# A change to a kernel

A Trainium2 kernel in Tile. Each change is traced through the code before it is run; then its result is given, and at the end why.

## The inputs

From the reference program:

~~~python
D_MODEL = 1024
BATCH = 1
SEQ = 1024
DEPTH = 1
CHUNK = 64
CONV_WIDTH = D_MODEL
CONV_GROUPS = 16
CONV_K = 3
LRU_WIDTH = D_MODEL
LRU_HEADS = 16
LRU_HEAD_DIM = LRU_WIDTH // LRU_HEADS
LRU_CONV_K = 4
LRU_C = 8.0
D_FF = ((-(-8 * D_MODEL // 3)) + 255) // 256 * 256
RMS_EPS = 1e-6
IN_WIDTHS = (CONV_WIDTH, CONV_WIDTH, CONV_WIDTH, LRU_WIDTH, LRU_WIDTH, D_MODEL, D_MODEL)
IN_TOTAL = sum(IN_WIDTHS)
SPLIT_POINTS = tuple(int(v) for v in np.cumsum(IN_WIDTHS)[:-1])
kernel_name = "hybrid_shortconv_rglru_gated_merge"
_drawn_inputs = setup_inputs
def setup_inputs(seed: int = 0) -> dict:
    key = jax.random.key(seed)
    ks = jax.random.split(key, 24)
    f32 = jnp.float32
    nrm = lambda k, shape, fan_in: jax.random.normal(k, shape, f32) * (fan_in ** -0.5)
    x = jax.random.normal(ks[0], (BATCH, SEQ, D_MODEL), f32)
    ln1_g = 1.0 + 0.02 * jax.random.normal(ks[1], (DEPTH, D_MODEL), f32)
    w_in = nrm(ks[2], (DEPTH, D_MODEL, IN_TOTAL), D_MODEL)
    conv_a_w = nrm(ks[3], (DEPTH, CONV_K, CONV_WIDTH), CONV_K)
    conv_b_w = nrm(ks[4], (DEPTH, LRU_CONV_K, LRU_WIDTH), LRU_CONV_K)
    conv_b_b = 0.02 * jax.random.normal(ks[5], (DEPTH, LRU_WIDTH), f32)
    lru_wa = nrm(ks[6], (DEPTH, LRU_HEADS, LRU_HEAD_DIM, LRU_HEAD_DIM), LRU_HEAD_DIM)
    lru_ba = 0.02 * jax.random.normal(ks[7], (DEPTH, LRU_WIDTH), f32)
    lru_wx = nrm(ks[8], (DEPTH, LRU_HEADS, LRU_HEAD_DIM, LRU_HEAD_DIM), LRU_HEAD_DIM)
    lru_bx = 0.02 * jax.random.normal(ks[9], (DEPTH, LRU_WIDTH), f32)
    u = jax.random.uniform(ks[10], (DEPTH, LRU_WIDTH), f32, 0.9, 0.999)
    s = u ** (1.0 / LRU_C)
    lru_lambda = jnp.log(s) - jnp.log1p(-s)
    w_out_a = nrm(ks[11], (DEPTH, CONV_WIDTH, D_MODEL), CONV_WIDTH)
    w_out_b = nrm(ks[12], (DEPTH, LRU_WIDTH, D_MODEL), LRU_WIDTH)
    gate_bias = 0.02 * jax.random.normal(ks[13], (DEPTH, 2, D_MODEL), f32)
    w_o = nrm(ks[14], (DEPTH, D_MODEL, D_MODEL), D_MODEL)
    ln2_g = 1.0 + 0.02 * jax.random.normal(ks[15], (DEPTH, D_MODEL), f32)
    w_ffn_gate = nrm(ks[16], (DEPTH, D_MODEL, D_FF), D_MODEL)
    w_ffn_up = nrm(ks[17], (DEPTH, D_MODEL, D_FF), D_MODEL)
    w_ffn_down = nrm(ks[18], (DEPTH, D_FF, D_MODEL), D_FF)
    final_g = 1.0 + 0.02 * jax.random.normal(ks[19], (D_MODEL,), f32)
    return {"x": x, "ln1_g": ln1_g, "w_in": w_in, "conv_a_w": conv_a_w,
            "conv_b_w": conv_b_w, "conv_b_b": conv_b_b, "lru_wa": lru_wa,
            "lru_ba": lru_ba, "lru_wx": lru_wx, "lru_bx": lru_bx,
            "lru_lambda": lru_lambda, "w_out_a": w_out_a, "w_out_b": w_out_b,
            "gate_bias": gate_bias, "w_o": w_o, "ln2_g": ln2_g,
            "w_ffn_gate": w_ffn_gate, "w_ffn_up": w_ffn_up,
            "w_ffn_down": w_ffn_down, "final_g": final_g}
def setup_inputs(seed=0):
    import zlib
    import numpy as np
    out = dict(_drawn_inputs(seed))
    spreads = {}
    factors = {'ln1_g': 2.743,
     'lru_ba': 59.662,
     'lru_bx': 54.703,
     'gate_bias': 8.0,
     'ln2_g': 12.072,
     'final_g': 8.047,
     'conv_b_b': 4.791}
    for name, (base, spread) in spreads.items():
        noise = np.random.default_rng([zlib.crc32(name.encode()), seed]).standard_normal(out[name].shape)
        drawn = base * np.exp(spread * noise) if base else spread * noise
        out[name] = __import__('jax').numpy.asarray(drawn.astype(out[name].dtype))
    for name, factor in factors.items():
        out[name] = (out[name] * factor).astype(out[name].dtype)
    return out
~~~

## The kernel

This version passes the check below.

~~~python
from contextlib import ExitStack
import concourse.bass as bass
import concourse.tile as tile
from concourse import mybir
from concourse._compat import with_exitstack
F32 = mybir.dt.float32
F32R = mybir.dt.float32r
AF = mybir.ActivationFunctionType
ALU = mybir.AluOpType
P = 128
T = 1024
D = 1024
KT = D // P
HN = 512
NFF = 22
EPS = 1e-6
GROUPS = (5, 5, 5, 4, 3)
V_CA, V_CB, V_CBB, V_BA, V_BX, V_LAM = 0, 24, 56, 64, 72, 80
V_GA, V_GB, V_G1, V_G2, V_GF = 88, 96, 104, 112, 120
NV = 128
C_B, C_C, C_X, C_XB, C_G, C_GA, C_GB = 0, 8, 16, 24, 32, 40, 48
@with_exitstack
def trunk(ctx: ExitStack, tc: tile.TileContext, xT, w_in, w_oa, w_ob, w_o, w_g, w_u, w_d, lru, vec, out):
    nc = tc.nc
    cp = ctx.enter_context(tc.tile_pool(name="cp", bufs=1))
    pa = ctx.enter_context(tc.tile_pool(name="pa", bufs=32))
    pt = ctx.enter_context(tc.tile_pool(name="pt", bufs=11))
    pw = ctx.enter_context(tc.tile_pool(name="pw", bufs=2))
    dr = ctx.enter_context(tc.tile_pool(name="dr", bufs=1, space=bass.MemoryType.DRAM))
    pp = ctx.enter_context(tc.tile_pool(name="pp", bufs=4, space=bass.MemoryType.PSUM))
    cnt = [0]
    def nm(s):
        cnt[0] += 1
        return f"{s}{cnt[0]}"
    def at(s):
        return pa.tile([P, T], F32R, tag="a", name=nm(s))
    def tt(s, dt=F32):
        return pt.tile([P, T], dt, tag="t", name=nm(s))
    def ps():
        return pp.tile([P, T], F32, tag="ps", name=nm("ps"))
    sc = cp.tile([P, NV], F32, name="sc")
    nc.gpsimd.dma_start(sc, vec)
    ones = cp.tile([P, P], F32R, name="ones")
    nc.vector.memset(ones.bitcast(F32), 1.0)
    epst = cp.tile([P, 1], F32, name="epst")
    nc.vector.memset(epst, EPS)
    def col(base, c):
        return sc[:, base + c : base + c + 1]
    def split(src, hi, lo):
        nc.scalar.activation(hi, src, AF.Copy)
        nc.vector.tensor_sub(lo, src, hi.bitcast(F32))
    def load_w(ap, n, dma=None):
        raw = pw.tile([P, n], F32, tag="raw", name=nm("raw"), bufs=3)
        hi = pw.tile([P, n], F32R, tag="whi", name=nm("whi"))
        lo = pw.tile([P, n], F32R, tag="wlo", name=nm("wlo"))
        nc.sync.dma_start(raw, ap)
        split(raw, hi, lo)
        return hi, lo
    def mm_k(pst, w, act, k, kw, start, stop, halves=(0, 1)):
        whi, wlo = w
        ahi, alo = act
        ws = slice(kw * P, (kw + 1) * P)
        for n, (l, r) in enumerate(((wlo, ahi), (whi, alo), (whi, ahi))):
            for h in halves:
                hs = slice(h * HN, (h + 1) * HN)
                nc.tensor.matmul(
                    pst[:, hs], lhsT=l[:, ws], rhs=r[:, hs],
                    start=start and n == 0, stop=stop and n == 2,
                )
    def mm(pst, w, acts):
        n = len(acts)
        for k in range(n):
            mm_k(pst, w, acts[k], k, k, k == 0, k == n - 1)
    def win(c):
        return w_in[c].rearrange("p k m -> p (k m)")
    lam = sc[:, V_LAM : V_LAM + 8]
    sp = cp.tile([P, 8], F32, name="sp")
    e1 = cp.tile([P, 8], F32, name="e1")
    e2 = cp.tile([P, 8], F32, name="e2")
    e3 = cp.tile([P, 8], F32, name="e3")
    cpos = cp.tile([P, 8], F32, name="cpos")
    cneg = cp.tile([P, 8], F32, name="cneg")
    nc.scalar.activation(e1, lam, AF.Abs)
    nc.scalar.activation(e1, e1, AF.Exp, scale=-1.0)
    nc.vector.tensor_scalar(e2, e1, 2.0, None, op0=ALU.add)
    nc.vector.reciprocal(e2, e2)
    nc.vector.tensor_mul(e1, e1, e2)
    nc.vector.tensor_mul(e2, e1, e1)
    nc.vector.tensor_scalar(e3, e2, 2.0 / 17, 2.0 / 15, op0=ALU.mult, op1=ALU.add)
    for d in (13, 11, 9, 7, 5, 3, 1):
        nc.vector.tensor_mul(e3, e3, e2)
        nc.vector.tensor_scalar(e3, e3, 2.0 / d, None, op0=ALU.add)
    nc.vector.tensor_mul(e3, e3, e1)
    nc.vector.tensor_scalar(sp, lam, -1.0, 0.0, op0=ALU.mult, op1=ALU.max)
    nc.vector.tensor_add(sp, sp, e3)
    nc.vector.tensor_scalar(cpos, sp, 8.0, None, op0=ALU.mult)
    nc.vector.tensor_scalar(cneg, sp, -8.0, None, op0=ALU.mult)
    def sum_sq(srcs_done, src, S):
        if srcs_done == 0:
            nc.scalar.activation(S, src, AF.Square)
        else:
            q = tt("sq")
            nc.scalar.activation(q, src, AF.Square)
            nc.gpsimd.tensor_add(S, S, q)
    def rstd(S, R):
        shi, slo = tt("shi", F32R), tt("slo", F32R)
        split(S, shi, slo)
        pst = ps()
        for n, s in enumerate((slo, shi)):
            for h in range(2):
                hs = slice(h * HN, (h + 1) * HN)
                nc.tensor.matmul(pst[:, hs], lhsT=ones, rhs=s[:, hs], start=n == 0, stop=n == 1)
        v, y = tt("v"), tt("y")
        nc.vector.tensor_scalar(v, pst, 1.0 / D, EPS, op0=ALU.mult, op1=ALU.add)
        nc.scalar.activation(y, v, AF.Sqrt)
        nc.vector.reciprocal(R, y)
        nc.vector.tensor_mul(v, v, R)
        nc.vector.scalar_tensor_tensor(v, v, -0.5, R, op0=ALU.mult, op1=ALU.mult)
        nc.vector.scalar_tensor_tensor(R, v, 1.5, R, op0=ALU.add, op1=ALU.mult)
    R = cp.tile([P, T], F32, name="R")
    order = [C_XB + 0, C_XB + 1, C_G + 0]
    S = tt("S")
    h1 = []
    first_w = []
    raws = []
    for c in range(KT):
        xt = tt("x")
        nc.sync.dma_start(xt, xT[c * P : (c + 1) * P, :])
        hi, lo = at("h"), at("h")
        nc.scalar.activation(hi, xt, AF.Copy, scale=col(V_G1, c))
        nc.vector.scalar_tensor_tensor(lo, xt, col(V_G1, c), hi.bitcast(F32), op0=ALU.mult, op1=ALU.subtract)
        h1.append((hi, lo))
        sum_sq(c, xt, S)
        if c < 3:
            raws.append(win(order[c]))
            if c < 2:
                first_w.append(load_w(raws[c], D))
    def conv_taps(u, src, base, nk):
        for k in range(nk - 1):
            sh = nk - 1 - k
            nc.vector.scalar_tensor_tensor(
                u[:, sh:], src[:, : T - sh], base(k), u[:, sh:], op0=ALU.mult, op1=ALU.add
            )
    yB = [None] * KT
    us = [None] * KT
    gel = [None] * KT
    def ev_xb(c):
        def f(p):
            xb, u = tt("xb"), tt("u")
            nc.vector.tensor_mul(xb, p, R)
            nc.scalar.activation(u, xb, AF.Identity, scale=col(V_CB + 24, c), bias=col(V_CBB, c))
            conv_taps(u, xb, lambda k: col(V_CB + 8 * k, c), 4)
            uh, ul = tt("uh", F32R), tt("ul", F32R)
            split(u, uh, ul)
            us[c] = (u, uh, ul)
        return f
    def ev_g(c):
        def f(p):
            g = tt("g")
            nc.vector.tensor_mul(g, p, R)
            nc.scalar.activation(g, g, AF.Gelu_apprx_tanh)
            gel[c] = g
            lru_tail(c)
        return f
    hs_ = [None] * KT
    def lru_core(c, pr, pi):
        u, uh, ul = us[c]
        r, i, a, w = tt("r"), tt("i"), tt("aa"), tt("w")
        nc.scalar.activation(r, pr, AF.Sigmoid, bias=col(V_BA, c))
        nc.scalar.activation(i, pi, AF.Sigmoid, bias=col(V_BX, c))
        nc.gpsimd.tensor_mul(i, i, u)
        nc.scalar.activation(a, r, AF.Exp, scale=cneg[:, c : c + 1])
        nc.scalar.activation(r, r, AF.Tanh, scale=cpos[:, c : c + 1])
        nc.scalar.activation(w, a, AF.Square)
        nc.vector.scalar_tensor_tensor(w, w, 1.0, r, op0=ALU.add, op1=ALU.mult)
        nc.scalar.activation(w, w, AF.Sqrt)
        nc.vector.tensor_mul(w, w, i)
        nc.vector.tensor_tensor_scan(r, a, w, 0.0, op0=ALU.mult, op1=ALU.add)
        hs_[c] = r
    def lru_tail(c):
        if hs_[c] is None or gel[c] is None:
            return
        g = gel[c]
        nc.vector.tensor_mul(g, hs_[c], g)
        hi, lo = at("yb"), at("yb")
        split(g, hi, lo)
        yB[c] = (hi, lo)
    def gates(c, w):
        _, uh, ul = us[c]
        pr, pi = ps(), ps()
        for g, pst in ((0, pr), (1, pi)):
            mm_k(pst, w, (uh, ul), 0, g, True, True)
        lru_core(c, pr, pi)
        lru_tail(c)
    items = []
    def proj(c, ev):
        def f(w):
            p = ps()
            mm(p, w, h1)
            ev(p)
        items.append((win(c), D, f))
    def gate_item(c):
        items.append((lru[c].rearrange("p g m -> p (g m)"), 2 * P, lambda w, c=c: gates(c, w)))
    def first(ws):
        pss = [ps() for _ in range(3)]
        for k in range(KT):
            for p, w in zip(pss, ws):
                mm_k(p, w, h1[k], k, k, k == 0, k == KT - 1)
        rstd(S, R)
        ev_xb(0)(pss[0])
        ev_xb(1)(pss[1])
        ev_g(0)(pss[2])
    first_w.append(load_w(raws[2], D))
    gate_item(0)
    for c in range(2, KT):
        proj(C_XB + c, ev_xb(c))
        proj(C_G + c - 1, ev_g(c - 1))
        gate_item(c - 1)
    proj(C_G + KT - 1, ev_g(KT - 1))
    gate_item(KT - 1)
    dsa = [dr.tile([P, T], F32, name=f"dsa{c}") for c in range(KT)]
    dmb = [dr.tile([P, T], F32, name=f"dmb{c}") for c in range(KT)]
    sgB = [None] * KT
    def ev_gate(m, base, keep):
        def f(p):
            g = tt("sg")
            nc.vector.tensor_mul(g, p, R)
            nc.scalar.activation(g, g, AF.Sigmoid, bias=col(base, m))
            if keep:
                sgB[m] = g
            else:
                nc.gpsimd.dma_start(dsa[m], g)
        return f
    def outb(m):
        def f(w):
            p = ps()
            mm(p, w, yB)
            g = sgB[m]
            nc.vector.tensor_mul(g, g, p)
            nc.gpsimd.dma_start(dmb[m], g)
        items.append((w_ob[m].rearrange("p k m -> p (k m)"), D, f))
    for m in range(KT):
        proj(C_GB + m, ev_gate(m, V_GB, True))
        proj(C_GA + m, ev_gate(m, V_GA, False))
        outb(m)
    yA = [None] * KT
    cxs = [None] * KT
    rr = [None]
    def ev_c(c):
        def f(p):
            if rr[0] is None:
                rr[0] = tt("rr")
                nc.vector.tensor_mul(rr[0], R, R)
            t = tt("c")
            nc.vector.tensor_mul(t, p, rr[0])
            cxs[c] = t
        return f
    def ev_x(c):
        def f(p):
            t = cxs[c]
            nc.vector.tensor_mul(t, t, p)
            cv = tt("cv")
            nc.scalar.activation(cv, t, AF.Copy, scale=col(V_CA + 16, c))
            conv_taps(cv, t, lambda k: col(V_CA + 8 * k, c), 3)
            cxs[c] = cv
        return f
    def ev_b(c):
        def f(p):
            b = tt("b")
            nc.vector.tensor_mul(b, p, R)
            nc.vector.tensor_mul(b, b, cxs[c])
            hi, lo = at("ya"), at("ya")
            split(b, hi, lo)
            yA[c] = (hi, lo)
        return f
    for c in range(KT):
        proj(C_C + c, ev_c(c))
        proj(C_X + c, ev_x(c))
        proj(C_B + c, ev_b(c))
    mg = [None] * KT
    def outa(m):
        def f(w):
            s, b = tt("s"), tt("mb")
            nc.gpsimd.dma_start(s, dsa[m])
            nc.gpsimd.dma_start(b, dmb[m])
            p = ps()
            mm(p, w, yA)
            nc.vector.tensor_mul(s, s, p)
            nc.vector.tensor_add(s, s, b)
            hi, lo = at("mg"), at("mg")
            split(s, hi, lo)
            mg[m] = (hi, lo)
        items.append((w_oa[m].rearrange("p k m -> p (k m)"), D, f))
    for m in range(KT):
        outa(m)
    x2 = [None] * KT
    h2 = [None] * KT
    s2 = [None]
    def wo(m):
        def f(w):
            x = tt("x2")
            nc.gpsimd.dma_start(x, xT[m * P : (m + 1) * P, :])
            p = ps()
            mm(p, w, mg)
            nc.vector.tensor_add(x, x, p)
            x2[m] = x
            hi, lo = at("h2"), at("h2")
            nc.scalar.activation(hi, x, AF.Copy, scale=col(V_G2, m))
            nc.vector.scalar_tensor_tensor(lo, x, col(V_G2, m), hi.bitcast(F32), op0=ALU.mult, op1=ALU.subtract)
            h2[m] = (hi, lo)
            if m == 0:
                s2[0] = tt("S2")
            sum_sq(m, x, s2[0])
        items.append((w_o[m].rearrange("p k m -> p (k m)"), D, f))
    for m in range(KT):
        wo(m)
    mids = [None] * NFF
    gs = [None]
    def ff_g(j):
        def f(w):
            p = ps()
            mm(p, w, h2)
            if j == 0:
                rstd(s2[0], R)
            g = tt("fg")
            nc.vector.tensor_mul(g, p, R)
            nc.scalar.activation(g, g, AF.Silu)
            gs[0] = g
        items.append((w_g[j].rearrange("p k m -> p (k m)"), D, f))
    def ff_u(j):
        def f(w):
            p = ps()
            mm(p, w, h2)
            g = gs[0]
            u = tt("fu")
            nc.vector.tensor_mul(u, p, R)
            nc.vector.tensor_mul(u, u, g)
            hi, lo = at("m"), at("m")
            split(u, hi, lo)
            mids[j] = (hi, lo)
        items.append((w_u[j].rearrange("p k m -> p (k m)"), D, f))
    def down(j0, n):
        for m in range(KT):
            def f(w, m=m):
                p = ps()
                mm(p, w, mids[j0 : j0 + n])
                nc.vector.tensor_add(x2[m], x2[m], p)
            items.append((w_d[m][:, j0 : j0 + n, :].rearrange("p k m -> p (k m)"), n * P, f))
    S3 = [None]
    def down_last(j0, n):
        for m in range(KT):
            def f(w, m=m):
                p = ps()
                mm(p, w, mids[j0 : j0 + n])
                nc.vector.tensor_add(x2[m], x2[m], p)
                if m == 0:
                    S3[0] = tt("S3")
                sum_sq(m, x2[m], S3[0])
            items.append((w_d[m][:, j0 : j0 + n, :].rearrange("p k m -> p (k m)"), n * P, f))
    ends = []
    j0 = 0
    for n in GROUPS:
        ends.append((j0, n))
        j0 += n
    gi = 0
    for j in range(NFF):
        ff_g(j)
        ff_u(j)
        if gi < len(ends) - 1:
            b, n = ends[gi]
            if (gi < len(ends) - 2 and j == b + n) or j == NFF - 1:
                down(b, n)
                gi += 1
    down_last(*ends[-1])
    AHEAD = 2
    loaded = {}
    def ensure(i):
        if i < len(items) and i not in loaded:
            loaded[i] = load_w(items[i][0], items[i][1])
    first(first_w)
    ensure(0)
    for i in range(len(items)):
        for d in range(AHEAD):
            ensure(i + d)
        items[i][2](loaded.pop(i))
    rstd(S3[0], R)
    for m in range(KT):
        nc.vector.scalar_tensor_tensor(x2[m], x2[m], col(V_GF, m), R, op0=ALU.mult, op1=ALU.mult)
        nc.sync.dma_start(out[m * P : (m + 1) * P, :], x2[m])
def kernel(x, ln1_g, w_in, conv_a_w, conv_b_w, conv_b_b, lru_wa, lru_ba, lru_wx, lru_bx, lru_lambda,
           w_out_a, w_out_b, gate_bias, w_o, ln2_g, w_ffn_gate, w_ffn_up, w_ffn_down, final_g):
    import numpy as np
    import concourse.bacc as bacc
    from concourse.bass_utils import run_bass_kernel_spmd
    def cols(a):
        a = np.asarray(a)
        return a.reshape(-1, KT, P).transpose(2, 0, 1).reshape(P, -1)
    def chunks(w):
        w = np.asarray(w)
        k, n = w.shape
        return np.ascontiguousarray(w.reshape(k // P, P, n // P, P).transpose(2, 1, 0, 3))
    vec = np.concatenate(
        [cols(a) for a in (conv_a_w[0], conv_b_w[0], conv_b_b[0], lru_ba[0], lru_bx[0], lru_lambda[0],
                           gate_bias[0], ln1_g[0], ln2_g[0], final_g)], axis=1)
    wa, wx = np.asarray(lru_wa)[0], np.asarray(lru_wx)[0]
    lru = np.zeros((KT, P, 2, P), wa.dtype)
    for c in range(KT):
        for g, w in enumerate((wa, wx)):
            lru[c, :64, g, :64] = w[2 * c]
            lru[c, 64:, g, 64:] = w[2 * c + 1]
    arrays = {
        "xT": np.ascontiguousarray(np.asarray(x)[0].T),
        "w_in": chunks(w_in[0]),
        "w_oa": chunks(w_out_a[0]),
        "w_ob": chunks(w_out_b[0]),
        "w_o": chunks(w_o[0]),
        "w_g": chunks(w_ffn_gate[0]),
        "w_u": chunks(w_ffn_up[0]),
        "w_d": chunks(w_ffn_down[0]),
        "lru": lru,
        "vec": np.ascontiguousarray(vec),
    }
    nc = bacc.Bacc("TRN2", target_bir_lowering=False, num_devices=1)
    args = [nc.dram_tensor(f"in_{n}", a.shape, mybir.dt.from_np(a.dtype), kind="ExternalInput").ap()
            for n, a in arrays.items()]
    o = nc.dram_tensor("out_0", (D, T), F32, kind="ExternalOutput").ap()
    with tile.TileContext(nc) as tc:
        trunk(tc, *args, o)
    r = run_bass_kernel_spmd(nc, [{f"in_{n}": a for n, a in arrays.items()}], core_ids=[0])
    return np.ascontiguousarray(r.results[0]["out_0"].T)[None]
~~~

## The check

Each version is built for the chip and then run in the instruction-level simulator with its race detector on. The run must end, and the outputs must be finite and agree with the reference within bounds. A version can fail by a data race, a semaphore race, a deadlock, NaN or inf, wrong values, a read of memory that it has not written, or a refusal by the build. The simulator fills memory that was never written with NaN and refuses most reads of bytes that still belong to an earlier tile. Tile gives a tile its slot at its first write; tiles of one tag take their slots in the order in which the code first writes them, while other ready work may be reordered; a deadlock over slots is found when the kernel is built.

## Change 1, to the kernel above

~~~diff
--- before.py
+++ after.py
@@ -15,12 +15,13 @@
 NFF = 22
 EPS = 1e-6
 GROUPS = (5, 5, 5, 4, 3)
+PIECES = ((0, 512), (512, 256), (768, 256))
 V_CA, V_CB, V_CBB, V_BA, V_BX, V_LAM = 0, 24, 56, 64, 72, 80
 V_GA, V_GB, V_G1, V_G2, V_GF = 88, 96, 104, 112, 120
 NV = 128
 C_B, C_C, C_X, C_XB, C_G, C_GA, C_GB = 0, 8, 16, 24, 32, 40, 48
 @with_exitstack
-def trunk(ctx: ExitStack, tc: tile.TileContext, xT, w_in, w_oa, w_ob, w_o, w_g, w_u, w_d, lru, vec, out):
+def trunk(ctx: ExitStack, tc: tile.TileContext, xT, w_in, w_first, w_oa, w_ob, w_o, w_g, w_u, w_d, lru, vec, out):
     nc = tc.nc
     cp = ctx.enter_context(tc.tile_pool(name="cp", bufs=1))
     pa = ctx.enter_context(tc.tile_pool(name="pa", bufs=32))
@@ -32,16 +33,16 @@
     def nm(s):
         cnt[0] += 1
         return f"{s}{cnt[0]}"
-    def at(s):
-        return pa.tile([P, T], F32R, tag="a", name=nm(s))
+    def at(s, dt=F32R):
+        return pa.tile([P, T], dt, tag="a", name=nm(s))
     def tt(s, dt=F32):
         return pt.tile([P, T], dt, tag="t", name=nm(s))
     def ps():
         return pp.tile([P, T], F32, tag="ps", name=nm("ps"))
     sc = cp.tile([P, NV], F32, name="sc")
     nc.gpsimd.dma_start(sc, vec)
-    ones = cp.tile([P, P], F32R, name="ones")
-    nc.vector.memset(ones.bitcast(F32), 1.0)
+    ones = cp.tile([P, P], F32, name="ones")
+    nc.vector.memset(ones, 1.0)
     epst = cp.tile([P, 1], F32, name="epst")
     nc.vector.memset(epst, EPS)
     def col(base, c):
@@ -73,6 +74,51 @@
             mm_k(pst, w, acts[k], k, k, k == 0, k == n - 1)
     def win(c):
         return w_in[c].rearrange("p k m -> p (k m)")
+    def sum_sq(first, src, S, add):
+        if first:
+            nc.scalar.activation(S, src, AF.Square)
+        else:
+            q = tt("sq")
+            nc.scalar.activation(q, src, AF.Square)
+            add(S, S, q)
+    def sum_all(parts, pst, n=T):
+        for i, s in enumerate(parts):
+            for h in range(0, n, HN):
+                hs = slice(h, min(h + HN, n))
+                nc.tensor.matmul(pst[:, hs], lhsT=ones, rhs=s[:, hs], start=i == 0, stop=i == len(parts) - 1)
+    def rstd(pst, R, v, y, n=T):
+        nc.scalar.activation(y, pst[:, :n], AF.Ln, scale=1.0 / D, bias=epst[:, 0:1])
+        nc.scalar.activation(y, y, AF.Exp, scale=-0.5)
+        nc.vector.tensor_scalar(v, pst[:, :n], 1.0 / D, EPS, op0=ALU.mult, op1=ALU.add)
+        nc.vector.tensor_mul(v, v, y)
+        nc.vector.scalar_tensor_tensor(v, v, -0.5, y, op0=ALU.mult, op1=ALU.mult)
+        nc.vector.scalar_tensor_tensor(R, v, 1.5, y, op0=ALU.add, op1=ALU.mult)
+    R = cp.tile([P, T], F32, name="R")
+    FIRST = (C_XB + 0, C_G + 0, C_GA + 0)
+    S = tt("S")
+    h1 = []
+    first_ps = [ps() for _ in FIRST]
+    first_s = ps()
+    def load_first(k):
+        w = load_w(w_first[k], len(FIRST) * P)
+        xt = tt("x")
+        nc.sync.dma_start(xt, xT[k * P : (k + 1) * P, :])
+        return w, xt
+    pend = [load_first(0), load_first(1)]
+    for k in range(KT):
+        if k + 2 < KT:
+            pend.append(load_first(k + 2))
+        w, xt = pend.pop(0)
+        hi, lo = at("h"), at("h")
+        nc.scalar.activation(hi, xt, AF.Copy, scale=col(V_G1, k))
+        nc.vector.scalar_tensor_tensor(lo, xt, col(V_G1, k), hi.bitcast(F32), op0=ALU.mult, op1=ALU.subtract)
+        h1.append((hi, lo))
+        sum_sq(k == 0, xt, S, nc.vector.tensor_add)
+        if k == KT - 1:
+            sum_all((S,), first_s)
+            rstd(first_s, R, tt("v"), tt("y"))
+        for n, p in enumerate(first_ps):
+            mm_k(p, w, h1[k], k, n, k == 0, k == KT - 1)
     lam = sc[:, V_LAM : V_LAM + 8]
     sp = cp.tile([P, 8], F32, name="sp")
     e1 = cp.tile([P, 8], F32, name="e1")
@@ -82,59 +128,19 @@
     cneg = cp.tile([P, 8], F32, name="cneg")
     nc.scalar.activation(e1, lam, AF.Abs)
     nc.scalar.activation(e1, e1, AF.Exp, scale=-1.0)
-    nc.vector.tensor_scalar(e2, e1, 2.0, None, op0=ALU.add)
+    nc.gpsimd.tensor_scalar(e2, e1, 2.0, None, op0=ALU.add)
     nc.vector.reciprocal(e2, e2)
-    nc.vector.tensor_mul(e1, e1, e2)
-    nc.vector.tensor_mul(e2, e1, e1)
-    nc.vector.tensor_scalar(e3, e2, 2.0 / 17, 2.0 / 15, op0=ALU.mult, op1=ALU.add)
+    nc.gpsimd.tensor_mul(e1, e1, e2)
+    nc.gpsimd.tensor_mul(e2, e1, e1)
+    nc.gpsimd.tensor_scalar(e3, e2, 2.0 / 17, 2.0 / 15, op0=ALU.mult, op1=ALU.add)
     for d in (13, 11, 9, 7, 5, 3, 1):
-        nc.vector.tensor_mul(e3, e3, e2)
-        nc.vector.tensor_scalar(e3, e3, 2.0 / d, None, op0=ALU.add)
-    nc.vector.tensor_mul(e3, e3, e1)
-    nc.vector.tensor_scalar(sp, lam, -1.0, 0.0, op0=ALU.mult, op1=ALU.max)
-    nc.vector.tensor_add(sp, sp, e3)
-    nc.vector.tensor_scalar(cpos, sp, 8.0, None, op0=ALU.mult)
-    nc.vector.tensor_scalar(cneg, sp, -8.0, None, op0=ALU.mult)
-    def sum_sq(srcs_done, src, S):
-        if srcs_done == 0:
-            nc.scalar.activation(S, src, AF.Square)
-        else:
-            q = tt("sq")
-            nc.scalar.activation(q, src, AF.Square)
-            nc.gpsimd.tensor_add(S, S, q)
-    def rstd(S, R):
-        shi, slo = tt("shi", F32R), tt("slo", F32R)
-        split(S, shi, slo)
-        pst = ps()
-        for n, s in enumerate((slo, shi)):
-            for h in range(2):
-                hs = slice(h * HN, (h + 1) * HN)
-                nc.tensor.matmul(pst[:, hs], lhsT=ones, rhs=s[:, hs], start=n == 0, stop=n == 1)
-        v, y = tt("v"), tt("y")
-        nc.vector.tensor_scalar(v, pst, 1.0 / D, EPS, op0=ALU.mult, op1=ALU.add)
-        nc.scalar.activation(y, v, AF.Sqrt)
-        nc.vector.reciprocal(R, y)
-        nc.vector.tensor_mul(v, v, R)
-        nc.vector.scalar_tensor_tensor(v, v, -0.5, R, op0=ALU.mult, op1=ALU.mult)
-        nc.vector.scalar_tensor_tensor(R, v, 1.5, R, op0=ALU.add, op1=ALU.mult)
-    R = cp.tile([P, T], F32, name="R")
-    order = [C_XB + 0, C_XB + 1, C_G + 0]
-    S = tt("S")
-    h1 = []
-    first_w = []
-    raws = []
-    for c in range(KT):
-        xt = tt("x")
-        nc.sync.dma_start(xt, xT[c * P : (c + 1) * P, :])
-        hi, lo = at("h"), at("h")
-        nc.scalar.activation(hi, xt, AF.Copy, scale=col(V_G1, c))
-        nc.vector.scalar_tensor_tensor(lo, xt, col(V_G1, c), hi.bitcast(F32), op0=ALU.mult, op1=ALU.subtract)
-        h1.append((hi, lo))
-        sum_sq(c, xt, S)
-        if c < 3:
-            raws.append(win(order[c]))
-            if c < 2:
-                first_w.append(load_w(raws[c], D))
+        nc.gpsimd.tensor_mul(e3, e3, e2)
+        nc.gpsimd.tensor_scalar(e3, e3, 2.0 / d, None, op0=ALU.add)
+    nc.gpsimd.tensor_mul(e3, e3, e1)
+    nc.gpsimd.tensor_scalar(sp, lam, -1.0, 0.0, op0=ALU.mult, op1=ALU.max)
+    nc.gpsimd.tensor_add(sp, sp, e3)
+    nc.gpsimd.tensor_scalar(cpos, sp, 8.0, None, op0=ALU.mult)
+    nc.gpsimd.tensor_scalar(cneg, sp, -8.0, None, op0=ALU.mult)
     def conv_taps(u, src, base, nk):
         for k in range(nk - 1):
             sh = nk - 1 - k
@@ -150,7 +156,7 @@
             nc.vector.tensor_mul(xb, p, R)
             nc.scalar.activation(u, xb, AF.Identity, scale=col(V_CB + 24, c), bias=col(V_CBB, c))
             conv_taps(u, xb, lambda k: col(V_CB + 8 * k, c), 4)
-            uh, ul = tt("uh", F32R), tt("ul", F32R)
+            uh, ul = at("uh"), at("ul")
             split(u, uh, ul)
             us[c] = (u, uh, ul)
         return f
@@ -201,23 +207,6 @@
         items.append((win(c), D, f))
     def gate_item(c):
         items.append((lru[c].rearrange("p g m -> p (g m)"), 2 * P, lambda w, c=c: gates(c, w)))
-    def first(ws):
-        pss = [ps() for _ in range(3)]
-        for k in range(KT):
-            for p, w in zip(pss, ws):
-                mm_k(p, w, h1[k], k, k, k == 0, k == KT - 1)
-        rstd(S, R)
-        ev_xb(0)(pss[0])
-        ev_xb(1)(pss[1])
-        ev_g(0)(pss[2])
-    first_w.append(load_w(raws[2], D))
-    gate_item(0)
-    for c in range(2, KT):
-        proj(C_XB + c, ev_xb(c))
-        proj(C_G + c - 1, ev_g(c - 1))
-        gate_item(c - 1)
-    proj(C_G + KT - 1, ev_g(KT - 1))
-    gate_item(KT - 1)
     dsa = [dr.tile([P, T], F32, name=f"dsa{c}") for c in range(KT)]
     dmb = [dr.tile([P, T], F32, name=f"dmb{c}") for c in range(KT)]
     sgB = [None] * KT
@@ -231,6 +220,14 @@
             else:
                 nc.gpsimd.dma_start(dsa[m], g)
         return f
+    gate_item(0)
+    for c in range(1, KT):
+        proj(C_XB + c, ev_xb(c))
+        proj(C_G + c, ev_g(c))
+        if c < KT - 1:
+            proj(C_GA + c, ev_gate(c, V_GA, False))
+        gate_item(c)
+    proj(C_GA + KT - 1, ev_gate(KT - 1, V_GA, False))
     def outb(m):
         def f(w):
             p = ps()
@@ -241,7 +238,6 @@
         items.append((w_ob[m].rearrange("p k m -> p (k m)"), D, f))
     for m in range(KT):
         proj(C_GB + m, ev_gate(m, V_GB, True))
-        proj(C_GA + m, ev_gate(m, V_GA, False))
         outb(m)
     yA = [None] * KT
     cxs = [None] * KT
@@ -310,7 +306,7 @@
             h2[m] = (hi, lo)
             if m == 0:
                 s2[0] = tt("S2")
-            sum_sq(m, x, s2[0])
+            sum_sq(m == 0, x, s2[0], nc.gpsimd.tensor_add)
         items.append((w_o[m].rearrange("p k m -> p (k m)"), D, f))
     for m in range(KT):
         wo(m)
@@ -321,7 +317,9 @@
             p = ps()
             mm(p, w, h2)
             if j == 0:
-                rstd(s2[0], R)
+                q = ps()
+                sum_all((s2[0],), q)
+                rstd(q, R, tt("v"), tt("y"))
             g = tt("fg")
             nc.vector.tensor_mul(g, p, R)
             nc.scalar.activation(g, g, AF.Silu)
@@ -346,17 +344,63 @@
                 mm(p, w, mids[j0 : j0 + n])
                 nc.vector.tensor_add(x2[m], x2[m], p)
             items.append((w_d[m][:, j0 : j0 + n, :].rearrange("p k m -> p (k m)"), n * P, f))
-    S3 = [None]
+    wl = []
+    def load_last(j0, n):
+        for m in range(0, KT, 2):
+            raw = pw.tile([P, T], F32, tag="raw", name=nm("raw"), bufs=3)
+            v = raw[:, : 2 * n * P]
+            for i in range(2):
+                nc.sync.dma_start(v[:, i * n * P : (i + 1) * n * P], w_d[m + i][:, j0 : j0 + n, :].rearrange("p k m -> p (k m)"))
+            hi, lo = at("wh"), at("wl")
+            split(v, hi[:, : 2 * n * P], lo[:, : 2 * n * P])
+            for i in range(2):
+                wl.append((hi[:, i * n * P : (i + 1) * n * P], lo[:, i * n * P : (i + 1) * n * P]))
+    def finish(pend):
+        o, n, xs, ss = pend
+        q = ps()
+        sum_all(ss, q, n)
+        Rp, v, y = (at("r", F32)[:, :n] for _ in range(3))
+        rstd(q[:, :n], Rp, v, y, n)
+        for m in range(KT):
+            if m == KT - 1:
+                nc.vector.scalar_tensor_tensor(xs[m], xs[m], col(V_GF, m), Rp, op0=ALU.mult, op1=ALU.mult)
+            elif m % 3 == 2:
+                nc.gpsimd.tensor_mul(xs[m], xs[m], Rp)
+            else:
+                nc.vector.tensor_mul(xs[m], xs[m], Rp)
+            nc.sync.dma_start(out[m * P : (m + 1) * P, o : o + n], xs[m])
     def down_last(j0, n):
-        for m in range(KT):
-            def f(w, m=m):
+        pend = None
+        for pi, (o, c) in enumerate(PIECES):
+            S3 = at("S3", F32)[:, :c]
+            xs = []
+            for m in range(KT):
                 p = ps()
-                mm(p, w, mids[j0 : j0 + n])
-                nc.vector.tensor_add(x2[m], x2[m], p)
+                for i in range(n):
+                    whi, wlo = wl[m]
+                    ahi, alo = mids[j0 + i]
+                    for z, (l, r) in enumerate(((wlo, ahi), (whi, alo), (whi, ahi))):
+                        nc.tensor.matmul(
+                            p[:, :c], lhsT=l[:, i * P : (i + 1) * P], rhs=r[:, o : o + c],
+                            start=i == 0 and z == 0, stop=i == n - 1 and z == 2,
+                        )
+                x = x2[m][:, o : o + c]
+                nc.vector.tensor_add(x, x, p[:, :c])
+                xs.append(x)
                 if m == 0:
-                    S3[0] = tt("S3")
-                sum_sq(m, x2[m], S3[0])
-            items.append((w_d[m][:, j0 : j0 + n, :].rearrange("p k m -> p (k m)"), n * P, f))
+                    nc.scalar.activation(S3, x, AF.Square)
+                else:
+                    q = at("sq", F32)[:, :c]
+                    nc.scalar.activation(q, x, AF.Square)
+                    if m < KT - 1:
+                        nc.gpsimd.tensor_add(S3, S3, q)
+                if m < KT - 1:
+                    nc.scalar.activation(x, x, AF.Copy, scale=col(V_GF, m))
+                if m == 1 and pend is not None:
+                    finish(pend)
+                    pend = None
+            pend = (o, c, xs, (S3, q))
+        finish(pend)
     ends = []
     j0 = 0
     for n in GROUPS:
@@ -368,25 +412,23 @@
         ff_u(j)
         if gi < len(ends) - 1:
             b, n = ends[gi]
-            if (gi < len(ends) - 2 and j == b + n) or j == NFF - 1:
+            if gi < len(ends) - 2 and j == b + n:
                 down(b, n)
                 gi += 1
-    down_last(*ends[-1])
+    items.append((None, 0, lambda w: load_last(*ends[-1])))
+    down(*ends[-2])
     AHEAD = 2
     loaded = {}
     def ensure(i):
         if i < len(items) and i not in loaded:
-            loaded[i] = load_w(items[i][0], items[i][1])
-    first(first_w)
-    ensure(0)
+            loaded[i] = load_w(items[i][0], items[i][1]) if items[i][1] else None
+    for p, ev in zip(first_ps, (ev_xb(0), ev_g(0), ev_gate(0, V_GA, False))):
+        ev(p)
     for i in range(len(items)):
         for d in range(AHEAD):
             ensure(i + d)
         items[i][2](loaded.pop(i))
-    rstd(S3[0], R)
-    for m in range(KT):
-        nc.vector.scalar_tensor_tensor(x2[m], x2[m], col(V_GF, m), R, op0=ALU.mult, op1=ALU.mult)
-        nc.sync.dma_start(out[m * P : (m + 1) * P, :], x2[m])
+    down_last(*ends[-1])
 def kernel(x, ln1_g, w_in, conv_a_w, conv_b_w, conv_b_b, lru_wa, lru_ba, lru_wx, lru_bx, lru_lambda,
            w_out_a, w_out_b, gate_bias, w_o, ln2_g, w_ffn_gate, w_ffn_up, w_ffn_down, final_g):
     import numpy as np
@@ -403,6 +445,8 @@
         [cols(a) for a in (conv_a_w[0], conv_b_w[0], conv_b_b[0], lru_ba[0], lru_bx[0], lru_lambda[0],
                            gate_bias[0], ln1_g[0], ln2_g[0], final_g)], axis=1)
     wa, wx = np.asarray(lru_wa)[0], np.asarray(lru_wx)[0]
+    wi = chunks(w_in[0])
+    first = np.ascontiguousarray(wi[[24, 32, 40]].transpose(2, 1, 0, 3)).reshape(KT, P, 3 * P)
     lru = np.zeros((KT, P, 2, P), wa.dtype)
     for c in range(KT):
         for g, w in enumerate((wa, wx)):
@@ -410,7 +454,8 @@
             lru[c, 64:, g, 64:] = w[2 * c + 1]
     arrays = {
         "xT": np.ascontiguousarray(np.asarray(x)[0].T),
-        "w_in": chunks(w_in[0]),
+        "w_in": wi,
+        "w_first": first,
         "w_oa": chunks(w_out_a[0]),
         "w_ob": chunks(w_out_b[0]),
         "w_o": chunks(w_o[0]),
~~~

### Trace

1. Hunks, in the diff's order.
 - `PIECES`, the `w_first` argument, and `at(s, dt=F32R)`, which adds a dtype to tag "a".
 - `ones` becomes F32.
 - New `sum_sq`, `sum_all` and `rstd`. The last uses Ln and Exp and takes v and y from its caller.
 - A streamed first phase with `first_ps` (3 tiles) and `first_s` (1) of tag "ps".
 - The lambda polynomial moves to gpsimd and after that phase.
 - `uh`, `ul` move from tag "t" to tag "a".
 - The item order changes: `C_GA` projections come earlier and `first` is gone.
 - `wo` and `ff_g` use the new helpers.
 - `load_last` and `finish` are new and `down_last` is rewritten, with slots of tag "a" for `wh`, `wl`, `S3`, `sq`, `r`.
 - The item list gets an entry with size 0.
 - The host builds `w_first`.

2. Host layout. `chunks` gives (chunk, p, k, m). `wi[[24, 32, 40]].transpose(2, 1, 0, 3)` gives (KT, P, 3, P), reshaped to (8, 128, 384). Chunks 24, 32, 40 are C_XB, C_G, C_GA, as in `FIRST`. `mm_k(p, w, h1[k], k, n, ...)` takes kw = n, columns n*128 of 384. The dict order xT, w_in, w_first, w_oa matches the signature. Correct.

3. Do three prefetched weights deadlock two slots of `whi`? At k=0, `pend` holds w0 and w1, and `load_first(2)` splits w2 before the matmuls of w0 appear in the code. The first write of w2's `whi` waits for w0's last matmul. That matmul needs h0, whose writes use tag "a", and x0, already loaded. Nothing in that chain needs w2. Ready work may pass the blocked write, and the order within tag "whi" stays w0, w1, w2. At k=5, w7 waits for w5 in the same way; k=6 and k=7 load nothing. `raw` has three slots: raw3 waits for the split of w0, which does not wait on raw3. No cycle.

4. Tag "t", 11 slots. In the first phase there are S, three x tiles and sq, then v and y at k=7: at most 7. Next come xb, u, g, sg, then r, i, aa, w with u and g live: about 8. In `wo` at m=7: eight x2, S2, sq = 10. At `ff_g(0)`: eight x2, S2, v, y = at most 11; S2's reader is the matmul in `sum_all`, issued earlier. It fits.

5. PSUM. Each "ps" tile is 4 KiB, two banks, and four tiles fill eight. `first_ps` and `first_s` take all four. The next tiles are pr and pi of `gates(0)`. They need releases from `ev_xb(0)`, `ev_g(0)`, `ev_gate(0, ...)` or `rstd`; all come before the item loop and need no further PSUM. In `ff_g(0)`, p and q are two tiles. In `down_last`, p per m and one q in `finish` rotate. No cycle.

6. Can the two reads of `pst` in `rstd` collide? ScalarE runs Ln on it and VectorE runs `tensor_scalar` on it, in the same banks. The Trainium skill's PSUM page says that even two reads by different engines in one bank and quadrant raise a collision. The framework's bank tracker orders any same-bank pair of two engines within a tensor, and these are one tile in both cases. Closed by that tracker.

7. Arithmetic of `rstd`. y = exp(-0.5 ln(s/D + eps)), then v = (s/D + eps)·y, v = -0.5·v·y, R = (v + 1.5)·y. This is one Newton step, so spline error in Ln or Exp is squared away. `epst` is written by a memset before this. The mean square is positive, so Ln gets no zero. `ones` and `S` are both F32, a plain fp32 matmul of 512 columns into one bank. No F32R operand reads unrounded data.

8. Tag "a", 32 slots. Entering c=7: h1 16, yB 14, then uh7 and ul7 make exactly 32. yB[7] then needs two. In `gates`, the `mm_k` calls read uh and ul before `lru_core` and `lru_tail`, and nothing reads those halves later, so they free without yB[7]. `outb` precedes ya, so ya takes yB's slots. mg and h2 rotate as before. Could the GA projection at c disturb this? It takes no "a" tile. Closes at 32 of 32.

9. FFN groups. `down` is appended at j=5, 10, 15 for starts 0, 5, 10. gi is then 3 and the condition is false. After the loop come the `load_last` item and `down(15, 4)`. Mids 15..21 are live, 14 slots, with h2's 16: 30. `load_last` takes 8, which need h2 to free. h2's last reader is `ff_u(21)`, earlier in the code. After that 14 + 8 = 22. In `down_last`: 6 mids, 8 weights, S3, sq, the pending S3 and q, 3 r. Far below 32.

10. `load_last`: n=3, `v` is 768 of 1024 columns. The two DMAs write 0:384 and 384:768, and `split` reads exactly 0:768. The slices in `wl` are within the written part: m=0 uses 0:384, m=7 uses 384:768 of the fourth pair. `raw` is 4 KiB, already that tag's maximum. The item has `items[i][1]` = 0, so `ensure` stores None and the lambda ignores it.

11. `down_last` by piece. (0, 512): m=0 writes S3 by Square, m=1..6 add q, m=7 leaves q separate, and `(S3, q)` covers all eight chunks. Does scaling x in place spoil the squares? Square reads x before `AF.Copy` with `V_GF` writes it, and dependencies order the two. `finish` multiplies m=7 by both gain and Rp, and the others by Rp only, as m < KT-1 were scaled. The first piece is finished at m=1 of (512, 256), the second at m=1 of (768, 256), the third after the loop. `sum_all` with n=256 gives one slice 0:256. Columns 0..1023 of every row chunk are stored once. The residual in those columns had its four `down` passes.

12. DRAM tiles: `dsa[0]` is written by the initial evictions, 1..6 in the loop, 7 after it. `dmb` is written in `outb`. `outa` reads both later. `dsa` and `ev_gate` are defined before first use.

13. Lambda block: gpsimd gets `tensor_scalar` with immediates, `tensor_mul` and `tensor_add`, all on SBUF. Each core reads its own partitions. The Abs, Exp and reciprocal steps on other engines are ordered as data dependencies. `cneg` and `cpos` are ready in code order before `lru_core(0)`. The pool multiply in `finish` for m=2 and 5 also uses SBUF only.

14. Space. pa 131072, pt 45056, raw 12288, whi and wlo 16384: 204800. cp: sc 512, ones 512, R 4096, six 32-byte tiles 192, epst at most 32: 5344. Total 210144, below about 208 KiB and unchanged by the diff, since `ones` keeps its size.

15. Weighing: no fault is found. The riskiest new access is the write of yB[7] with tag "a" full. It closes on `mm_k(pst, w, (uh, ul), 0, g, True, True)` preceding `lru_core(c, pr, pi)`. The remaining doubt is in builder details, such as `bitcast` on a slice in `split`. The forecast is a pass.

Verdict before the run: it passes the check (chance of passing: 86 in 100).

### Result

The version passed the check.

## Why change 1 passed

A near version deadlocked:

~~~text
DeadlockException: Deadlock detected!
Tile Rp1048_9404 (needed by I-9412, InstTensorScalarPtr from kernel.py::96) is waiting for a slot of tag 't' of pool 'pt' (bufs=11); all of that tag's slots are held by S31043_9372, v1049_9405, x2562_4901, x2570_4965, x2578_5030, x2586_5095, x2594_5160, x2602_5225, x2610_5290, x2618_5355, y1050_9406.
If the tiles on a line above must be live at the same time, raise bufs= for their tag or give some of them another tag.
  line 473, in kernel: with tile.TileContext(nc) as tc:
~~~

From that version to this one:

~~~diff
--- before.py
+++ after.py
@@ -34,6 +34,6 @@
         cnt[0] += 1
         return f"{s}{cnt[0]}"
-    def at(s):
-        return pa.tile([P, T], F32R, tag="a", name=nm(s))
+    def at(s, dt=F32R):
+        return pa.tile([P, T], dt, tag="a", name=nm(s))
     def tt(s, dt=F32):
         return pt.tile([P, T], dt, tag="t", name=nm(s))
@@ -87,6 +87,5 @@
                 hs = slice(h, min(h + HN, n))
                 nc.tensor.matmul(pst[:, hs], lhsT=ones, rhs=s[:, hs], start=i == 0, stop=i == len(parts) - 1)
-    def rstd(pst, R, n=T):
-        v, y = tt("v")[:, :n], tt("y")[:, :n]
+    def rstd(pst, R, v, y, n=T):
         nc.scalar.activation(y, pst[:, :n], AF.Ln, scale=1.0 / D, bias=epst[:, 0:1])
         nc.scalar.activation(y, y, AF.Exp, scale=-0.5)
@@ -118,5 +117,5 @@
         if k == KT - 1:
             sum_all((S,), first_s)
-            rstd(first_s, R)
+            rstd(first_s, R, tt("v"), tt("y"))
         for n, p in enumerate(first_ps):
             mm_k(p, w, h1[k], k, n, k == 0, k == KT - 1)
@@ -321,5 +320,5 @@
                 q = ps()
                 sum_all((s2[0],), q)
-                rstd(q, R)
+                rstd(q, R, tt("v"), tt("y"))
             g = tt("fg")
             nc.vector.tensor_mul(g, p, R)
@@ -361,6 +360,6 @@
         q = ps()
         sum_all(ss, q, n)
-        Rp = tt("Rp")[:, :n]
-        rstd(q, Rp, n)
+        Rp, v, y = (at("r", F32)[:, :n] for _ in range(3))
+        rstd(q[:, :n], Rp, v, y, n)
         for m in range(KT):
             if m == KT - 1:
@@ -374,5 +373,5 @@
         pend = None
         for pi, (o, c) in enumerate(PIECES):
-            S3 = tt("S3")[:, :c]
+            S3 = at("S3", F32)[:, :c]
             xs = []
             for m in range(KT):
@@ -392,5 +391,5 @@
                     nc.scalar.activation(S3, x, AF.Square)
                 else:
-                    q = tt("sq")[:, :c]
+                    q = at("sq", F32)[:, :c]
                     nc.scalar.activation(q, x, AF.Square)
                     if m < KT - 1:
~~~

The easiest place to break is `finish(pend)` called at `m == 1` of the next piece. All eight `x2` tiles are live, and the new piece's `S3` is already written by Square and still needed.

In the near version v, y, `Rp` and `S3` all used tag 't' with 11 slots. The holders printed are eight x2 tiles, S31043, v1049 and y1050, which is 11. Rp1048 is the twelfth, since `rstd` writes its R last, while v and y are still needed. The name numbers fit: S3 1043, two PSUM tiles, a sq, `q`, then Rp 1048, so S31043 is the new piece's sum. It cannot be freed before this piece's later squares are added, and Rp must get its slot in order.

The passing version writes `Rp, v, y = (at("r", F32)[:, :n] for _ in range(3))` and `S3 = at("S3", F32)[:, :c]`. Tag 't' then holds only the eight x2 there. Tag "a" holds at most 6 mids, 8 weight tiles, two S3, two sq and 3 r, 21 of 32. The deciding rule, that a tile waits for a free slot of its tag, comes from the message and the code. The deadlock gave no program.

The trace in hindsight. The forecast was right. Step 9 decided it by counting "6 mids, 8 weights, S3, sq, the pending S3 and q, 3 r", 21 of 32. Step 4 counted tag "t" only as far as `ff_g(0)`, not at `finish`. Step 15 ranked yB[7] as riskiest, but the near run broke at `finish`, whose slots step 9 had covered. Step 4's "about 8" is an estimate. The pass settles for the checker the full 32 slots of tag "a" and the doubt over `bitcast` on a slice. The chip was not run.

To carry over. When a final stage is cut into pieces whose epilogue runs inside the next piece, count the tag's slots at that call: long-lived tiles, the new piece's accumulator, and every scratch tile, including the result written last.
